# A change to a kernel

A Trainium2 kernel in raw Bass. Each change is traced through the code before it is run; then its result is given, and at the end why.

## The inputs

From the reference program:

~~~python
D_MODEL = 1024
BATCH = 1
SEQ = 2048
DEPTH = 1
D_MIX = D_MODEL
HG_HEADS = 4
HG_DK = 64
HG_DV = 64
HG_WIDTH = HG_HEADS * HG_DV
HG_CHUNK = 64
POOL_WINDOWS = (2, 4, 8, 16)
POOL_GROUPS = len(POOL_WINDOWS)
POOL_GDIM = 64
POOL_WIDTH = POOL_GROUPS * POOL_GDIM
ATT_HEADS = 8
ATT_KV_HEADS = 2
ATT_HDIM = 64
ATT_WIDTH = ATT_HEADS * ATT_HDIM
WINDOW = 128
ATT_BLOCK = WINDOW
D_FF = 2816
CONV_WIDTH = 3
EPS = 1e-6
IN_COLS = (HG_HEADS * HG_DK, HG_HEADS * HG_DK, HG_WIDTH, HG_WIDTH, POOL_WIDTH,
           ATT_WIDTH, ATT_KV_HEADS * ATT_HDIM, ATT_KV_HEADS * ATT_HDIM)
IN_SPLITS = tuple(int(s) for s in np.cumsum(IN_COLS)[:-1])
D_IN = sum(IN_COLS)
kernel_name = 'hymba_style_hybrid_block'
_drawn_inputs = setup_inputs
def setup_inputs(seed: int = 0) -> dict:
    key = jax.random.key(seed)
    ks = jax.random.split(key, 20)
    def nrm(k, shape, scale):
        return jax.random.normal(k, shape, jnp.float32) * scale
    return {
        'x': nrm(ks[0], (BATCH, SEQ, D_MODEL), 1.0),
        'c': nrm(ks[1], (BATCH, D_MODEL), 1.0),
        'w_ada': nrm(ks[2], (DEPTH, D_MODEL, 6 * D_MODEL), D_MODEL ** -0.5),
        'b_ada': nrm(ks[3], (DEPTH, 6 * D_MODEL), 0.01),
        'g_pre_mix': 1.0 + nrm(ks[4], (DEPTH, D_MODEL), 0.1),
        'g_post_mix': 1.0 + nrm(ks[5], (DEPTH, D_MODEL), 0.1),
        'w_in': nrm(ks[6], (DEPTH, D_MODEL, D_IN), D_MODEL ** -0.5),
        'hg_lb_logits': nrm(ks[7], (DEPTH, HG_HEADS * HG_DK), 1.0),
        'hg_norm': 1.0 + nrm(ks[8], (DEPTH, HG_DV), 0.1),
        'pool_w': nrm(ks[9], (DEPTH, POOL_GROUPS, POOL_GDIM, POOL_GDIM), POOL_GDIM ** -0.5),
        'pool_scale': 1.0 + nrm(ks[10], (DEPTH, POOL_WIDTH), 0.1),
        'attn_sinks': nrm(ks[11], (DEPTH, ATT_HEADS), 1.0),
        'w_out': nrm(ks[12], (DEPTH, D_MIX, D_MODEL), D_MIX ** -0.5),
        'g_pre_ffn': 1.0 + nrm(ks[13], (DEPTH, D_MODEL), 0.1),
        'g_post_ffn': 1.0 + nrm(ks[14], (DEPTH, D_MODEL), 0.1),
        'w_up': nrm(ks[15], (DEPTH, D_MODEL, 2 * D_FF), D_MODEL ** -0.5),
        'conv_w': nrm(ks[16], (DEPTH, CONV_WIDTH, 2 * D_FF), CONV_WIDTH ** -0.5),
        'conv_b': nrm(ks[17], (DEPTH, 2 * D_FF), 0.01),
        'w_down': nrm(ks[18], (DEPTH, D_FF, D_MODEL), D_FF ** -0.5),
    }
def setup_inputs(seed=0):
    import zlib
    import numpy as np
    out = dict(_drawn_inputs(seed))
    spreads = {}
    factors = {'b_ada': 3.644, 'attn_sinks': 8.0, 'conv_b': 8.0}
    for name, (base, spread) in spreads.items():
        noise = np.random.default_rng([zlib.crc32(name.encode()), seed]).standard_normal(out[name].shape)
        drawn = base * np.exp(spread * noise) if base else spread * noise
        out[name] = jnp.asarray(drawn.astype(out[name].dtype))
    for name, factor in factors.items():
        out[name] = (out[name] * factor).astype(out[name].dtype)
    return out
~~~

## The kernel

This version passes the check below. Parts that the changes do not touch are left out, as marked.

~~~python
import concourse.bass as bass
from concourse import mybir
from contextlib import ExitStack
P = 128
D = 1024
S = 2048
BT = 512
NB = S // BT
TT = BT // P
KD = D // P
DIN = 2048
FF = 2816
# ... lines 13 to 22 left out
UK = 8
RING = 4
IN_PAIRS = (2, 0, 4, 14, 6, 10, 12, 8)
U_IN, U_OUT = 16, 8
OFF_OUT = U_IN
OUT_K = ((4, 5), (6, 7), (0, 1), (2, 3))
NS = (2, 2, 2, 2, 3)
NF = len(NS)
LG = NF - 1
ST0 = tuple(sum(NS[:f]) for f in range(NF))
STEPS = sum(NS)
PRODUCTS = ("A11 B11", "A12 B21", "S1 T1", "S2 T2", "S4 B22", "S3 T3", "A22 T4")
# ... lines 35 to 81 stand in the diff
ADA_SETS = 6 * D // 512
# ... lines 83 to 88 left out
FILL = {0: (13, 4, 8), 1: (14, 0, 2), 2: (14, 2, 5), 3: (14, 5, 8), 4: (15, 0, 2), 5: (15, 2, 4), 6: (15, 4, 6), 7: (15, 6, 8)}
# ... lines 90 to 96 stand in the diff
    def __call__(self, ins):
        self.n += 1
        ins.then_inc(self.sem, 1)
        self.eng.wait_ge(self.sem, self.base + self.n)
def hymba_block(nc, x, c, w_ada, b_ada, g_pre_mix, g_post_mix, w_in, hg_norm, pool_w, pool_scale,
# ... lines 102 to 111 left out
    w_in_d = w_in.rearrange("l (k p) n -> p (l k) n", p=P)
# ... lines 113 to 119 stand in the diff
            return at.enter_context(nc.sbuf_tensor(name, shape, dt))
        def sem(name):
            return ctx.enter_context(nc.semaphore(name))
# ... lines 123 to 128 left out
        raw = sb("raw", [P, 2, UK, 256])
        slot_at = lambda v: wt[:, v, :, :, :] if v < RING else wt_more[:, v - RING, :, :, :]
        wh, wl = (lambda v: slot_at(v)[:, 0, :, :]), (lambda v: slot_at(v)[:, 1, :, :])
# ... lines 132 to 135 left out
        T32 = sb("T32", [P, 2, BT])
# ... lines 137 to 174 left out
        XN = sb("XN", [P, TT, D], fp32, nrm)
# ... lines 176 to 193 left out
        A = mb("A", [P, TT, HH, CH])
# ... lines 195 to 224 left out
        Y = fb("Y", [P, TT, D])
# ... lines 226 to 252 left out
        ps = ctx.enter_context(nc.psum_tensor("ps", [P, 8, 512], fp32))
        names = """ada0 ada1 ada2 ada3 ada4 ada5 ada6 ada7 ada8 ada9 ada_taken ada_col ident_ready params2 mod_read ab_ready next_loaded next_sq next_r raw0 raw1 w_hi w_lo unit_done ada_mm params const_ready stage_tr stage_taken cact_ready dg_ready
          g_mm g_taken x_loaded out_stored prep_r xn_ready prep_tr t32_ready t32_hi xn_high y_read t32_split acc_taken softplus logk k_ready qk_ready
          b_ready q_softplus q_sub q_exp q_ready bexp qe_ready kdd kdexp kd_ready lev_sub lev_exp z_ready level_mm level_taken
# ... lines 257 to 276 stand in the diff
            def rows(dst, p0, src, n):
                sp.dma_start(stage[p0:p0 + n, dst, :], src.rearrange("l (r q) -> (l r) q", q=P)).then_inc(s["params"], 16)
            def load(slot, src, kt):
                sp.dma_start(raw[:, slot, 0:kt, :], src).then_inc(s[f"raw{slot}"], 16)
            def load_ada(e, h):
                slot, _ = ada_use(e, h)
# ... lines 283 to 310 left out
                             pool_w[0, a:4 - a:3 - 2 * a, :, :].rearrange("g c d -> c g d")).then_inc(s["params2"], 16)
# ... lines 312 to 336 stand in the diff
                sp.dma_start(XR[:], x_d[ds(b * BT, BT), :].rearrange("(t p) d -> p t d", p=P))\
# ... lines 338 to 350 left out
            def first_block():
# ... lines 352 to 399 left out
                sp.wait_ge(s["prep_tr"], 16)
                for r in range(4):
# ... lines 402 to 415 stand in the diff
                        if 0 < f < LG and i == 0 and u == 3:
                            for r in range(4):
# ... lines 418 to 449 stand in the diff
# ... lines 450 to 454 left out
        def _(pool):
# ... lines 456 to 500 left out
            def low(n):
# ... lines 502 to 534 stand in the diff
# ... lines 535 to 540 left out
            def ada_rows(e):
                for h in range(2):
                    slot, use = ada_use(e, h)
# ... lines 544 to 568 left out
            def gate_rows(i):
                pe.wait_ge(s["dg_ready"], i + 1)
# ... lines 571 to 583 stand in the diff
                    mm(ps[:, bank, :], w, hTl[:, k, :], start=False, stop=False)
                    ins = mm(ps[:, bank, :], wl(slot)[:, k, :], hTh[:, k, :], start=False, stop=(k == KD - 1))
# ... lines 586 to 727 left out
                def tokens_g():
                    pe.wait_ge(s["acc_taken"], eb_ + 10)
                    token_major((5, 6), [two_tiles(UT, 0, g) for g in range(2)])
                for u in range(2 if first else 0, 6):
# ... lines 732 to 741 stand in the diff
# ... lines 742 to 903 left out
                for k in range(4, KD):
# ... lines 905 to 922 stand in the diff
                            pe.wait_ge(s["t32_ready"], tb + (4 + k + 1))
                            pe.wait_ge(s["acc_taken"], eb_ + (E_IN + k - 3))
# ... lines 925 to 929 left out
                def up_tile(n, k):
                    slot = slot_of(b, n)
                    mm(ps[:, 0, :], wh(slot)[:, k, :], hTh[:, k, :], start=(k == 0), stop=False)
                    mm(ps[:, 0, :], wl(slot)[:, k, :], hTh[:, k, :], start=False, stop=False)
                    pe.wait_ge(s["t32_split"], tb + (4 + k + 1))
# ... lines 935 to 942 stand in the diff
                            pe.wait_ge(s["t32_ready"], tb + 12)
                        elif q == 2:
                            pe.wait_ge(s["acc_taken"], eb_ + (E_IN + 4 * (ST0[f] + 1) + 2 + t + 1))
                        else:
                            name, count = evac(b, *((f - 1, 6), (f - 1, 1), None, (f, 0), (f, 2), (f, 3), (f, 5))[q], t)
                            pe.wait_ge(s[name], count)
                        tok = slice(t * P, t * P + P)
                        bank = BANK[q] + t
                        for k in range(2):
                            pe.wait_ge(s["p_ready"], b * (2 * STEPS) + (2 * (ST0[f] + k) + (1 if LEFT[q] < 3 else 2)))
                            h, l = pTh[:, k, LEFT[q], tok], pTl[:, k, LEFT[q], tok]
                            w_hi_, w_lo_ = (flat3(w(slot_of(b, n)))[:, k * 512:k * 512 + 512] for w in (wh, wl))
                            mm(ps[:, bank, :], h, w_hi_, start=(k == 0 and q < 3), stop=False, skip_group_check=True)
                            mm(ps[:, bank, :], l, w_hi_, start=False, stop=False, skip_group_check=True)
                            ins = mm(ps[:, bank, :], h, w_lo_, start=False, stop=(k == 1), skip_group_check=True)
                        if t == 0:
                            ins.then_inc(s["dn_tile"], 1)
                    ins.then_inc(s["unit_done"], 1)
                def hidden(k, t):
                    return tuple(y[:].rearrange("p i j n -> p (i j n)")[:, k * BT + t * P:k * BT + t * P + P] for y in (pTh, pTl))
# ... lines 963 to 973 stand in the diff
                                transposed(k, 4 + k % 4, range(TT)).then_inc(s["prep_tr"], 1)
                        free = None
                        weights(n)
                        if u < 4:
                            pe.wait_ge(s["p_ready"], b * (2 * STEPS) + (2 * ST0[LG] + DN_K[i][-1] + 1))
                            if u == 0:
# ... lines 980 to 986 stand in the diff
                            last_down_units()
# ... lines 988 to 994 stand in the diff
                        for i, n in enumerate(units):
                            for j, k in enumerate(DN_K[2 + i]):
                                h, l = hidden(k, t)
                                w_hi_, w_lo_ = (flat3(w(slot_of(b, n)))[:, j * 512:j * 512 + 512] for w in (wh, wl))
# ... lines 999 to 1007 left out
# ... lines 1008 to 1015 stand in the diff
# ... lines 1016 to 1021 left out
        def _(act):
# ... lines 1023 to 1052 left out
            for k in range(KD):
# ... lines 1054 to 1062 left out
                if k >= 2:
                    act.wait_ge(s["t32_split"], k - 1)
                act.activation(T32[:, k % 2, :], ps[:, 4 + k % 4, :], ACT.Identity, scale=AB[:, 0, 0, k:k + 1],
# ... lines 1066 to 1088 stand in the diff
                        i = ADA_AFTER[u] - ADA_PRE
                        act.wait_ge(s["ada_col"], ADA_PRE + i + 1)
                        act.activation(MOD[:, 16 + 4 * i:20 + 4 * i], ps[:, ADA_BANK, 0:4], ACT.Copy).then_inc(s["mod_read"], 1)
# ... lines 1092 to 1316 left out
                for u in (2, 3):
                    refill(OFF_OUT + U_OUT + u)
                def up_step(f, i):
# ... lines 1320 to 1330 stand in the diff
                    take_up(0)
# ... lines 1332 to 1340 left out
# ... lines 1341 to 1367 stand in the diff
# ... lines 1368 to 1374 left out
                for f in range(NF):
                    for i in range(NS[f]):
# ... lines 1377 to 1388 stand in the diff
                        step(act.activation(cv[:, t, :], Y[:, t, 0:512], ACT.Square, accum_out=oh[:, 0, t:t + 1]))
# ... lines 1390 to 1405 left out
        def _(dve):
            V = nc.vector
            tt, ts, stt = V.tensor_tensor, V.tensor_scalar, V.scalar_tensor_tensor
            pre_ = Steps(dve, s["dve_up"])
# ... lines 1410 to 1477 left out
# ... lines 1478 to 1483 stand in the diff
                    dve.wait_ge(s["prep_r"], b * TT + t + 1)
                    if t == TT - 1:
                        ts(XN[:, t, 0:P], ident[:], rs[:, 2, t:t + 1], None, ALU.mult).then_inc(s["xn_ready"], 1)
# ... lines 1487 to 1489 left out
                def split(q, k):
                    dve.wait_ge(s["t32_ready"], tb + (q + 1))
                    V.tensor_copy(hTh[:, k, :], T32[:, q % 2, :]).then_inc(s["t32_hi"], 1)
                    dve.wait_ge(s["t32_hi"], b * 20 + (q + 1))
                    tt(hTl[:, k, :], T32[:, q % 2, :], hTh[:, k, :].bitcast(fp32), ALU.subtract)\
                        .then_inc(s["t32_split"], 1)
# ... lines 1496 to 1687 left out
                n_pre = pre_.n
                def tile_done(ph, n, t):
# ... lines 1690 to 1696 stand in the diff
# ... lines 1697 to 1712 left out
# ... lines 1713 to 1745 stand in the diff
                            if last:
                                dve.wait_ge(s["y_added"], sums_ + (4 * n + t + 1))
                                step(tt(XN[:, t, n * 512:n * 512 + 512], y, G[:, 1, n * 512:n * 512 + 512], ALU.mult))
                                if n and t:
                                    finished(t - 1, slice(0, D))
                def up_step(f, i):
                    st_ = ST0[f] + i
# ... lines 1753 to 1770 left out
                    def token_half_sums():
# ... lines 1772 to 1775 left out
                        up(tt(s2, s1, a11, ALU.subtract))
                        tt(s4, a12, s2, ALU.subtract).then_inc(s["sums_ready"], 1)
# ... lines 1778 to 1790 stand in the diff
# ... lines 1791 to 1794 left out
                    if f == LG and i == 2 and not last:
                        dve.wait_ge(s["next_r"], b + 2)
                        for t in range(TT):
                            ts(XN[:, t, :], XN[:, t, :], rs[:, 0, t:t + 1], None, ALU.mult).then_inc(s["xn_ready"], 1)
                    conv(2)
# ... lines 1800 to 1813 stand in the diff
# ... lines 1814 to 1841 left out
~~~

## The check

Each version is built for the chip and then run in the instruction-level simulator with its race detector on. The run must end, and the outputs must be finite and agree with the reference within bounds. A version can fail by a data race, a semaphore race, a deadlock, NaN or inf, wrong values, a read of memory that it has not written, or a refusal by the build. The simulator fills memory that was never written with NaN and refuses most reads of bytes that still belong to an earlier tile.

## Change 1, to the kernel above

~~~diff
--- before.py
+++ after.py
@@ -35,47 +35,78 @@
 LEFT = (0, 2, 3, 4, 6, 5, 1)
 BANK = (4, 6, 2, 4, 2, 4, 4)
 DEST = ((2, 0), (2, 0), (0, 1), (2, 1), (2, 1), (0, 1), (0, 0))
-RAW_OF = (0, 1, 4, 0, 3, 2, 1)
-T_TURN = {2: 1, 5: 2, 3: 3, 6: 4}
+FINAL = {(2, 0): 1, (2, 1): 4, (0, 1): 5, (0, 0): 6}
+SUM_AT = {2: 0, 3: 3, 5: 2, 6: 1}
+SUM_TURN = {2: 1, 5: 2, 3: 3, 6: 4}
+SUMS = tuple(sorted(SUM_AT))
+QUARTER_OF = (0, 1, None, 4)
 COPIES, ADDS = (0, 2, 3, 6), (1, 4, 5)
-Y_SUMS = 2 * len(ADDS) + (LG - 1) * 14
-Y_ADDS = Y_SUMS + 8
-FINAL = {(2, 0): 1, (2, 1): 4, (0, 1): 5, (0, 0): 6}
 DN_K = ((0, 1), (2,), (3, 4), (5,))
-def sequence():
-    up, down, n = {}, {}, U_IN + U_OUT
-    for f in range(NF):
-        for i in range(NS[f]):
-            for u in range(4):
-                up[f, i, u], n = n, n + 1
-                if f and i == 0 and u == 1:
-                    down[f - 1] = n
-                    n += 7
-    down[LG] = n
-    return up, down, n + 8
-UP_UNIT, DN_UNIT, UNITS = sequence()
-assert UNITS % RING == 0
-UP_OF = {n: key for key, n in UP_UNIT.items()}
-DN_OF = {DN_UNIT[f] + q: (f, q) for f in range(LG) for q in range(7)}
+class Plan:
+    def __init__(self, per_group):
+        self.up, self.down, n = {}, {}, U_IN + U_OUT
+        for f in range(NF):
+            for i in range(NS[f]):
+                for u in range(4):
+                    self.up[f, i, u], n = n, n + 1
+                    if f and i == 0 and u == 1:
+                        self.down[f - 1] = n
+                        n += per_group
+        self.down[LG] = n
+        self.units = n + 8
+        self.up_of = {n: key for key, n in self.up.items()}
+        self.dn_of = {self.down[f] + q: (f, q) for f in range(LG) for q in range(per_group)}
+    def width(self, n):
+        return 512 * len(DN_K[(n - self.down[LG]) % 4]) if n >= self.down[LG] else 1024
+FIRST, REST = Plan(4), Plan(7)
+assert FIRST.units % RING == 0
+def row_of(n):
+    if n < U_IN + U_OUT:
+        return n
+    if n in FIRST.up_of:
+        return REST.up[FIRST.up_of[n]]
+    if n in FIRST.dn_of:
+        f, r = FIRST.dn_of[n]
+        return None if QUARTER_OF[r] is None else REST.down[f] + QUARTER_OF[r]
+    return REST.down[LG] + n - FIRST.down[LG]
+def kept(n):
+    return sum(row_of(m) is not None for m in range(n % RING, n + 1, RING))
 def pair_of(n):
-    if n in UP_OF:
-        f, i, u = UP_OF[n]
+    if n in FIRST.up_of:
+        f, i, u = FIRST.up_of[n]
         return (U_IN + U_OUT) // 2 + 2 * (ST0[f] + i) + u // 2, u % 2
-    if n >= DN_UNIT[LG]:
-        v = n - DN_UNIT[LG]
+    if n >= FIRST.down[LG]:
+        v = n - FIRST.down[LG]
         return (U_IN + U_OUT) // 2 + 2 * STEPS + v // 2, v % 2
     return n // 2, n % 2
-def width(n):
-    return 512 * len(DN_K[(n - DN_UNIT[LG]) % 4]) if n >= DN_UNIT[LG] else 1024
+def is_sum(n):
+    return n in REST.dn_of and REST.dn_of[n][1] in SUMS
 SLOTS = 6
 LATER = (4, 5, 0, 1, 2, 3)
 def slot_of(b, n):
-    return LATER[((b - 1) * UNITS + n) % SLOTS] if b else n % RING
+    return LATER[((b - 1) * REST.units + n) % SLOTS] if b else n % RING
+def fetched(b, n):
+    g = (b - 1) * REST.units + n
+    return sum(not is_sum(m) or m >= REST.units for m in range(g % SLOTS, g + 1, SLOTS))
+def stored(n):
+    return sum(is_sum(m) for m in range(n % SLOTS, n + 1, SLOTS))
+def before(b):
+    if not b:
+        return 0, 0, 0
+    return FIRST.units + (b - 1) * REST.units, Y_ADDS0 + (b - 1) * Y_ADDS, 6 * LG + (b - 1) * 7 * LG
+Y_SUMS0 = (LG - 1) * 8
+Y_ADDS0 = Y_SUMS0 + 8
+Y_SUMS = 2 * len(ADDS) + (LG - 1) * 14
+Y_ADDS = Y_SUMS + 8
 def evac(b, f, q, t):
+    y0 = before(b)[1]
+    if b == 0:
+        return ("y_copied", 4 * q + t + 1) if f == 0 else ("y_added", (f - 1) * 8 + 4 * q + t + 1)
     if f == 0:
-        name, of = ("y_copied", COPIES) if q in COPIES else ("y_added", ADDS)
-        return name, b * (8 if q in COPIES else Y_ADDS) + (2 * of.index(q) + t + 1)
-    return "y_added", b * Y_ADDS + (2 * len(ADDS) + (f - 1) * 14 + 2 * q + t + 1)
+        return ("y_copied", b * 8 + (2 * COPIES.index(q) + t + 1)) if q in COPIES else ("y_added", y0 + 2 * ADDS.index(q) + t + 1)
+    return "y_added", y0 + (2 * len(ADDS) + (f - 1) * 14 + 2 * q + t + 1)
+def final(b, t, n):
+    return evac(b, LG - 1, FINAL[t // 2 * 2, n], t % 2) if b else evac(b, LG - 1, n, t)
 E_IN = U_IN
 EVACS = E_IN + 4 * STEPS
 G_BANKS = (4, 7, 4, 7)
@@ -90,7 +121,8 @@
 def ada_use(e, h):
     slot = ADA_SLOT[e][h]
     return slot, sum(s == slot for p in ADA_SLOT[:e] for s in p) + 1
-ACT_STEPS, DVE_STEPS, UP_STEPS = 28, 76, 19 * sum(NS[:LG]) + 16 * NS[LG]
+ACT_STEPS, DVE_STEPS = 28, 76
+UP_STEPS0, UP_STEPS = 16 * STEPS, 19 * ST0[LG] + 16 * NS[LG]
 class Steps:
     def __init__(self, eng, sem, base=0):
         self.eng, self.sem, self.base, self.n = eng, sem, base, 0
@@ -113,7 +145,7 @@
     w_out_d = w_out.rearrange("l (k p) n -> p (l k) n", p=P)
     w_up_d = w_up.rearrange("l (k p) n -> p (l k) n", p=P)
     w_down_d = w_down.rearrange("l (k p) n -> p (l k) n", p=P)
-    split_w = nc.dram_tensor("split_w", [UNITS, P, 2, UK * P], fp32, kind="Internal").ap()
+    split_w = nc.dram_tensor("split_w", [REST.units, P, 2, UK * P], fp32, kind="Internal").ap()
     ctx = ExitStack()
     with ctx:
         def sb(name, shape, dt=fp32, at=ctx):
@@ -257,20 +289,22 @@
           tok_tr tok_taken dstate_mm state_ready pool_ready pool_mm intra_mm hgo_mm hgo_taken oss_ready or_ready g_softplus g_sub g_exp o_squared o_ready hgt_tr
           k_copied att_hi att_lo p_norm p_norm_a recip vd_ready p_masked s_mm row_max probs es_ready p_tr p_copied pv_mm tile_done half_ready premul fin_r fin_done conv_done gelu_done
           prod_ready sums_ready ph_ready p_ready y_added y_copied dn_tile t_added dq0 dq1 dq2 dq3 act_steps dve_steps dve_up act_ada pool_steps pe_fence dve_fence
-          kept0 kept1 kept2 kept3 pair0 pair1 pair2 pair3 pair4 pair5""".split()
+          kept0 kept1 kept2 kept3 sum0 sum1 sum2 sum3 sum4 sum5 pair0 pair1 pair2 pair3 pair4 pair5""".split()
         s = {n: sem(n) for n in names}
         hidden_at = lambda y, k: y[:].rearrange("p i j n -> p (i j n)")[:, k * BT:k * BT + BT]
         flat3 = lambda y: y.rearrange("p k n -> p (k n)")
-        def quarter(r):
-            return XN[:, r, :] if r < 4 else T32[:].rearrange("p a n -> p (a n)")
         def split_place(n):
-            hi, lo = (flat3(w(n % RING))[:, 0:width(n)] for w in (wh, wl))
-            if n in DN_OF:
-                return quarter(RAW_OF[DN_OF[n][1]]), hi, lo
+            width = FIRST.width(n)
+            hi, lo = (flat3(w(n % RING))[:, 0:width] for w in (wh, wl))
+            if n in FIRST.dn_of:
+                return XN[:, FIRST.dn_of[n][1], :], hi, lo
             pair, half = pair_of(n)
-            if n in UP_OF or n < OFF_OUT:
+            if n in FIRST.up_of or n < OFF_OUT:
                 return raw[:, pair % 2, :, half * P:half * P + P], wh(n % RING), wl(n % RING)
-            return flat3(raw[:, pair % 2, :, :])[:, half * 1024:half * 1024 + width(n)], hi, lo
+            return flat3(raw[:, pair % 2, :, :])[:, half * 1024:half * 1024 + width], hi, lo
+        def sum_place(n):
+            f, q = REST.dn_of[n]
+            return XN[:, SUM_AT[q], :], flat3(wh(slot_of(1, n))), flat3(wl(slot_of(1, n)))
         block = ctx.enter_context(nc.Block())
         @block.sync
         def _(sp):
@@ -312,25 +346,35 @@
             sp.wait_ge(s["ada_mm"], 1)
             load_set(4)
             sp.sem_inc(s["out_stored"], 64)
+            def both(slot):
+                return slot_at(slot).rearrange("p a k n -> p a (k n)").bitcast(fp32)
             def keep(n):
-                src = slot_at(n % RING).rearrange("p a k n -> p a (k n)").bitcast(fp32)
-                if width(n) == UK * P:
-                    sp.dma_start(split_w[n], src).then_inc(s[f"kept{n % RING}"], 16)
+                row, width = row_of(n), FIRST.width(n)
+                if row is None:
+                    return
+                if width == UK * P:
+                    sp.dma_start(split_w[row], both(n % RING)).then_inc(s[f"kept{n % RING}"], 16)
                 else:
-                    sp.dma_start(split_w[n][:, :, 0:width(n)], src[:, :, 0:width(n)]).then_inc(s[f"kept{n % RING}"], 16)
+                    sp.dma_start(split_w[row][:, :, 0:width], both(n % RING)[:, :, 0:width]).then_inc(s[f"kept{n % RING}"], 16)
+            def keep_sum(n):
+                slot, (f, q) = slot_of(1, n), REST.dn_of[n]
+                sp.wait_ge(s["w_lo"], FIRST.units + 4 * f + SUMS.index(q) + 1)
+                sp.dma_start(split_w[n], both(slot)).then_inc(s[f"sum{slot}"], 16)
             def fetch(b, n):
-                slot = slot_of(b, n)
+                slot, width = slot_of(b, n), REST.width(n)
                 if b == 1:
-                    sp.wait_ge(s[f"kept{n % RING}"], 16 * (n // RING + 1))
-                dst = slot_at(slot).rearrange("p a k n -> p a (k n)").bitcast(fp32)
-                if width(n) == UK * P:
-                    sp.dma_start(dst, split_w[n]).then_inc(s[f"pair{slot}"], 16)
+                    first_n = next(m for m in range(FIRST.units) if row_of(m) == n)
+                    sp.wait_ge(s[f"kept{first_n % RING}"], 16 * kept(first_n))
+                    if n >= SLOTS and is_sum(n - SLOTS):
+                        sp.wait_ge(s[f"sum{slot}"], 16 * stored(n - SLOTS))
+                if width == UK * P:
+                    sp.dma_start(both(slot), split_w[n]).then_inc(s[f"pair{slot}"], 16)
                 else:
-                    sp.dma_start(dst[:, :, 0:width(n)], split_w[n][:, :, 0:width(n)]).then_inc(s[f"pair{slot}"], 16)
+                    sp.dma_start(both(slot)[:, :, 0:width], split_w[n][:, :, 0:width]).then_inc(s[f"pair{slot}"], 16)
             def load_quarter(f, r):
                 par, half = r % 2, r // 2
                 j0 = 2 * ST0[f]
-                sp.dma_start(quarter(r).rearrange("p (k n) -> p k n", n=512),
+                sp.dma_start(XN[:, r, :].rearrange("p (k n) -> p k n", n=512),
                              w_down_d[:, j0 + par:j0 + 4:2, half * 512:half * 512 + 512]).then_inc(s[f"dq{r}"], 16)
             def load_x(b):
                 sp.wait_ge(s["pv_mm"], b * 8 + 8)
@@ -402,14 +446,14 @@
                     load_quarter(0, r)
                 def load_last(p):
                     rows_ = 2 * ST0[LG] + 3 * (p % 2)
-                    pair, _ = pair_of(DN_UNIT[LG] + 2 * p)
+                    pair, _ = pair_of(FIRST.down[LG] + 2 * p)
                     sp.dma_start(by512(flat3(raw[:, pair % 2, :, :])[:, 0:1536]),
                                  w_down_d[:, rows_:rows_ + 3, (p // 2) * 512:(p // 2) * 512 + 512]).then_inc(s[f"raw{pair % 2}"], 16)
-                for n in range(OFF_OUT + U_OUT, UNITS):
+                for n in range(OFF_OUT + U_OUT, FIRST.units):
                     sp.wait_ge(s["w_lo"], n + 1)
                     keep(n)
-                    if n in UP_OF:
-                        f, i, u = UP_OF[n]
+                    if n in FIRST.up_of:
+                        f, i, u = FIRST.up_of[n]
                         k = 2 * (ST0[f] + i) + u // 2 + 2
                         if u % 2:
                             load_up(k) if k < 2 * STEPS else load_last(k - 2 * STEPS)
@@ -418,32 +462,45 @@
                                 load_quarter(f, r)
                         if f == LG and i == 0 and u == 2:
                             load_next(0)
-                    elif n >= DN_UNIT[LG]:
-                        p = (n - DN_UNIT[LG]) // 2
-                        if n % 2 != DN_UNIT[LG] % 2 and p + 2 < 4:
+                    elif n >= FIRST.down[LG]:
+                        p = (n - FIRST.down[LG]) // 2
+                        if (n - FIRST.down[LG]) % 2 and p + 2 < 4:
                             load_last(p + 2)
                 for n in range(SLOTS):
                     if n < 2:
-                        sp.wait_ge(s["w_lo"], UNITS)
+                        sp.wait_ge(s["w_lo"], FIRST.units)
                     else:
-                        sp.wait_ge(s["unit_done"], UNITS + n - SLOTS + 1)
-                        sp.wait_ge(s[f"kept{n - 2}"], 4 * UNITS)
+                        sp.wait_ge(s["unit_done"], FIRST.units + n - SLOTS + 1)
+                        sp.wait_ge(s[f"kept{n - 2}"], 16 * kept(FIRST.units - SLOTS + n))
                     fetch(1, n)
                 store_out(0)
             def later_block(b, last):
-                ub_ = b * UNITS
+                ub_ = before(b)[0]
                 def refill(n):
+                    if b == 1 and is_sum(n):
+                        return
                     sp.wait_ge(s["unit_done"], ub_ + (n - SLOTS + 1))
                     fetch(b, n)
                 for u in range(SLOTS, OFF_OUT + SLOTS):
                     refill(u)
                 load_x(b)
-                for n in range(OFF_OUT + SLOTS, UNITS):
+                for n in range(OFF_OUT + SLOTS, REST.units):
                     refill(n)
-                    if n == UP_UNIT[LG, 0, 2] and not last:
+                    if b == 1 and is_sum(n - 2):
+                        keep_sum(n - 2)
+                    if n in REST.up_of and b == 1:
+                        f, i, u = REST.up_of[n]
+                        if f < LG and i == 0 and u == 2:
+                            if f:
+                                sp.wait_ge(s["w_lo"], FIRST.units + 4 * f)
+                            else:
+                                sp.wait_ge(s["prep_tr"], b * 16 + 16)
+                            for r in (0, 2, 3, 1):
+                                load_quarter(f, r)
+                    if n == REST.up[LG, 0, 2] and not last:
                         load_next(b)
                 for u in range(0 if last else SLOTS):
-                    sp.wait_ge(s["unit_done"], ub_ + (UNITS + u - SLOTS + 1))
+                    sp.wait_ge(s["unit_done"], ub_ + (REST.units + u - SLOTS + 1))
                     fetch(b + 1, u)
                 store_out(b, last)
             first_block()
@@ -502,33 +559,25 @@
                 src, hi, lo = split_place(n)
                 pool.wait_ge(s["w_hi"], n + 1)
                 pool.tensor_tensor(lo, src, hi.bitcast(fp32), ALU.subtract).then_inc(s["w_lo"], 1)
-            def differ(out_, a, c):
-                pool.tensor_tensor(quarter(out_), quarter(a), quarter(c), ALU.subtract).then_inc(s["t_added"], 1)
             pool.wait_ge(s["w_lo"], RING)
-            for n in range(RING, UNITS):
+            for n in range(RING, FIRST.units):
                 pool.wait_ge(s["unit_done"], n - RING + 1)
                 low(n)
-                if n in UP_OF and UP_OF[n][0] < LG and UP_OF[n][1:] == (1, 1):
-                    f = UP_OF[n][0]
-                    if f == 0:
-                        pool.wait_ge(s["t32_split"], 8 + 12)
-                    else:
-                        pool.wait_ge(s["w_lo"], DN_UNIT[f - 1] + 7)
-                    for r in (0, 2):
-                        pool.wait_ge(s[f"dq{r}"], 16 * (f + 1))
-                    differ(4, 2, 0)
-                    pool.wait_ge(s["dq3"], 16 * (f + 1))
-                    pool.wait_ge(s["t_added"], 4 * f + 1)
-                    differ(2, 3, 2)
-                if n in DN_OF and DN_OF[n][1] == 0:
-                    f = DN_OF[n][0]
-                    pool.wait_ge(s["w_lo"], n + 1)
-                    differ(0, 3, 4)
-                if n in DN_OF and DN_OF[n][1] == 3:
-                    f = DN_OF[n][0]
-                    pool.wait_ge(s["w_lo"], DN_UNIT[f] + 2)
-                    pool.wait_ge(s["t_added"], 4 * f + 3)
-                    differ(1, 1, 0)
+            def differ(f, turn, out_, a, c):
+                for r in (a, c):
+                    pool.wait_ge(s[f"dq{r}"], 16 * (LG + f + 1))
+                if turn > 1:
+                    pool.wait_ge(s["t_added"], 4 * f + turn - 1)
+                pool.tensor_tensor(XN[:, out_, :], XN[:, a, :], XN[:, c, :], ALU.subtract).then_inc(s["t_added"], 1)
+            for f in range(LG):
+                differ(f, 1, 0, 2, 0)
+                differ(f, 2, 2, 3, 2)
+                differ(f, 3, 3, 3, 0)
+                differ(f, 4, 1, 1, 3)
+                for j, q in enumerate(SUMS):
+                    src, hi, lo = sum_place(REST.down[f] + q)
+                    pool.wait_ge(s["w_hi"], FIRST.units + 4 * f + j + 1)
+                    pool.tensor_tensor(lo, src, hi.bitcast(fp32), ALU.subtract).then_inc(s["w_lo"], 1)
         @block.tensor
         def _(pe):
             mm, tr = nc.tensor.matmul, nc.tensor.transpose
@@ -571,13 +620,18 @@
                 mm(ps[:, G_BANKS[i], :], ones[:], DG(i),
                    start=True, stop=True).then_inc(s["g_mm"], 1)
             def one_block(b, first, last=False):
-                ub_, eb_, tb = b * UNITS, b * EVACS, b * 20 + 8
+                plan = FIRST if first else REST
+                ub_, eb_, tb = before(b)[0], b * EVACS, b * 20 + 8
                 def weights(n):
                     if first:
                         pe.wait_ge(s["w_hi"], n + 1)
                         pe.wait_ge(s["w_lo"], n + 1)
+                    elif b == 1 and is_sum(n):
+                        f, q = REST.dn_of[n]
+                        pe.wait_ge(s["w_hi"], FIRST.units + 4 * f + SUMS.index(q) + 1)
+                        pe.wait_ge(s["w_lo"], FIRST.units + 4 * f + SUMS.index(q) + 1)
                     else:
-                        pe.wait_ge(s[f"pair{slot_of(b, n)}"], 16 * (((b - 1) * UNITS + n) // SLOTS + 1))
+                        pe.wait_ge(s[f"pair{slot_of(b, n)}"], 16 * fetched(b, n))
                 def k_tile(slot, k, bank):
                     w = wh(slot)[:, k, :]
                     mm(ps[:, bank, :], w, hTh[:, k, :], start=(k == 0), stop=False)
@@ -732,10 +786,10 @@
                     if not first and u < 2:
                         pe.wait_ge(s["t32_ready"], tb - 1 + u)
                     if not first and u < 4:
-                        pe.wait_ge(s["y_added"], b * Y_ADDS - 8 + u + 1)
+                        pe.wait_ge(s["y_added"], before(b)[1] - 8 + u + 1)
                     unit(u)
                 if not first:
-                    pe.wait_ge(s["y_added"], b * Y_ADDS)
+                    pe.wait_ge(s["y_added"], before(b)[1])
                 unit(6, {3: tokens_v})
                 level(0, 2)
                 level(1, 2)
@@ -905,18 +959,18 @@
                     transposed(k, k, (TT - 1,)).then_inc(s["prep_tr"], 1)
                 def up_units(f, i, us):
                     for u in us:
-                        n, at = UP_UNIT[f, i, u], 4 * (ST0[f] + i) + u
+                        n, at = plan.up[f, i, u], 4 * (ST0[f] + i) + u
                         weights(n)
                         if f == 0:
                             pe.wait_ge(s["t32_ready"], tb + (4 + u + 1))
                         pe.wait_ge(s["acc_taken"], eb_ + (E_IN + at - 3))
-                        if f and i == 0 and u >= 2:
+                        if f and i == 0 and u >= 2 and not first:
                             name, count = evac(b, f - 1, 4, u - 2)
                             pe.wait_ge(s[name], count)
                         for k in range(KD):
                             k_tile(slot_of(b, n), k, u)
                 def first_two_up_units():
-                    n = UP_UNIT[0, 0, 0]
+                    n = plan.up[0, 0, 0]
                     for k in range(KD + 1):
                         if k < 2:
                             weights(n + k)
@@ -935,8 +989,33 @@
                     ins = mm(ps[:, 0, :], wh(slot)[:, k, :], hTl[:, k, :], start=False, stop=(k == KD - 1))
                     if k == KD - 1:
                         ins.then_inc(s["unit_done"], 1)
+                def plain_half(f, half):
+                    units = [FIRST.down[f] + 2 * half + par for par in range(2)]
+                    for i in range(2):
+                        for par, n in enumerate(units):
+                            if i == 0:
+                                weights(n)
+                            pe.wait_ge(s["p_ready"], 2 * (ST0[f] + i) + par + 1)
+                            w_hi_, w_lo_ = (flat3(w(n % RING))[:, i * 512:i * 512 + 512] for w in (wh, wl))
+                            for t in range(TT):
+                                if i == 0 and par == 0:
+                                    if half:
+                                        name, count = evac(0, f, 0, t)
+                                    elif f:
+                                        name, count = evac(0, f - 1, 1, t)
+                                    else:
+                                        name, count = "t32_ready", tb + 12
+                                    pe.wait_ge(s[name], count)
+                                h, l = hidden(2 * i + par, t)
+                                mm(ps[:, 4 + t, :], h, w_hi_, start=(i == 0 and par == 0), stop=False)
+                                mm(ps[:, 4 + t, :], l, w_hi_, start=False, stop=False)
+                                ins = mm(ps[:, 4 + t, :], h, w_lo_, start=False, stop=(i == 1 and par == 1))
+                                if i == 1 and par == 1 and t < TT - 1:
+                                    ins.then_inc(s["dn_tile"], 1)
+                            if i == 1:
+                                ins.then_inc(s["unit_done"], 1)
                 def down_unit(f, q):
-                    n = DN_UNIT[f] + q
+                    n = REST.down[f] + q
                     weights(n)
                     for t in range(2):
                         if q < 2 and f == 0:
@@ -963,11 +1042,11 @@
                 def last_down():
                     late = 1 if first else 0
                     for u in range(8):
-                        i, n = u % 4, DN_UNIT[LG] + u
+                        i, n = u % 4, plan.down[LG] + u
                         if not last and u in (0, 1 + late, 2 + late):
                             if u == 0:
                                 pe.wait_ge(s["xn_ready"], b * 8 + 12)
-                                pe.wait_ge(s["y_added"], b * Y_ADDS + Y_SUMS)
+                                pe.wait_ge(s["y_added"], before(b)[1] + (Y_SUMS0 if first else Y_SUMS))
                             for k in range(4) if u == 0 else (2 * (u - late) + 2, 2 * (u - late) + 3):
                                 if k >= 4:
                                     pe.wait_ge(s["t32_ready"], tb + (12 + k - 3))
@@ -980,7 +1059,7 @@
                                 free = ("acc_taken", eb_ + EVACS - 3)
                         elif u == 4:
                             if last:
-                                pe.wait_ge(s["y_added"], b * Y_ADDS + Y_SUMS)
+                                pe.wait_ge(s["y_added"], before(b)[1] + (Y_SUMS0 if first else Y_SUMS))
                             else:
                                 pe.wait_ge(s["t32_ready"], tb + 20)
                         elif u == 6 and last:
@@ -988,7 +1067,7 @@
                             break
                         product_tm(n, u // 4, DN_K[i], 1, hidden, i == 0, i == 3, free)
                 def last_down_units():
-                    units = [DN_UNIT[LG] + u for u in (6, 7)]
+                    units = [plan.down[LG] + u for u in (6, 7)]
                     for n in units:
                         weights(n)
                     for t in range(TT):
@@ -1008,8 +1087,8 @@
                 up_units(0, 1, range(4))
                 for f in range(1, NF):
                     up_units(f, 0, (0, 1))
-                    for q in range(7):
-                        down_unit(f - 1, q)
+                    for q in range(2 if first else 7):
+                        plain_half(f - 1, q) if first else down_unit(f - 1, q)
                     up_units(f, 0, (2, 3))
                     for i in range(1, NS[f]):
                         up_units(f, i, range(4))
@@ -1066,23 +1145,31 @@
                                bias=AB[:, 0, 1, k:k + 1]).then_inc(s["t32_ready"], 1)
             high(3)
             def one_block(b, first, last=False):
-                ub_, eb_, tb = b * UNITS, b * EVACS, b * 20 + 8
+                plan = FIRST if first else REST
+                ub_, eb_, tb = before(b)[0], b * EVACS, b * 20 + 8
                 step = Steps(act, s["act_steps"], b * ACT_STEPS)
                 def refill(n):
-                    if n >= UNITS or not first:
+                    if n >= FIRST.units or not first:
                         return
                     act.wait_ge(s["unit_done"], n - RING + 1)
-                    act.wait_ge(s[f"kept{n % RING}"], 16 * (n // RING))
-                    if n in DN_OF:
-                        f, q = DN_OF[n]
-                        if q in T_TURN:
-                            act.wait_ge(s["t_added"], 4 * f + T_TURN[q])
-                        else:
-                            act.wait_ge(s[f"dq{RAW_OF[q]}"], 16 * (f + 1))
+                    act.wait_ge(s[f"kept{n % RING}"], 16 * kept(n - RING))
+                    if n in FIRST.dn_of:
+                        f, r = FIRST.dn_of[n]
+                        act.wait_ge(s[f"dq{r}"], 16 * (f + 1))
                     else:
                         pair, _ = pair_of(n)
                         act.wait_ge(s[f"raw{pair % 2}"], 16 * (pair // 2 + 1))
                     high(n)
+                def sum_high(n):
+                    if b != 1 or not is_sum(n):
+                        return
+                    f, q = REST.dn_of[n]
+                    src, hi, _ = sum_place(n)
+                    act.wait_ge(s["unit_done"], ub_ + (n - SLOTS + 1))
+                    if is_sum(n - SLOTS):
+                        act.wait_ge(s[f"sum{slot_of(1, n)}"], 16 * stored(n - SLOTS))
+                    act.wait_ge(s["t_added"], 4 * f + SUM_TURN[q])
+                    act.activation(hi, src, ACT.Copy).then_inc(s["w_hi"], 1)
                 def modulation(u):
                     if first and u in ADA_AFTER:
                         ada_take(ADA_AFTER[u])
@@ -1320,11 +1407,12 @@
                     st_ = ST0[f] + i
                     m, jb = b * (4 * STEPS) + 4 * st_, b * (2 * STEPS) + 2 * st_
                     def take_up(u):
-                        n = UP_UNIT[f, i, u]
+                        n = plan.up[f, i, u]
                         act.wait_ge(s["unit_done"], ub_ + (n + 1))
                         act.wait_ge(s["conv_done"], m + (u + 1))
                         act.activation(ub[:, u, 2:], ps[:, u, :], ACT.Copy).then_inc(s["acc_taken"], 1)
                         refill(n + RING)
+                        sum_high(n + SLOTS)
                     def gelu(u):
                         act.wait_ge(s["conv_done"], m + (4 + u + 1))
                         act.activation(cv[:, u, :], cv[:, u, :], ACT.Gelu_apprx_tanh).then_inc(s["gelu_done"], 1)
@@ -1341,27 +1429,29 @@
                     if f == LG and i == NS[LG] - 1:
                         act.preload_act_table_set("natural_log_exp_and_others")
                     flat = lambda y: y.rearrange("p a n -> p (a n)")
-                    if f == LG:
+                    if f == LG or first:
                         for u in range(2):
                             act.wait_ge(s["prod_ready"], jb + (u + 1))
                             act.activation(hidden_at(pTh, 2 * i + u), flat(P32[:, 2 * u:2 * u + 2, :]), ACT.Copy).then_inc(s["ph_ready"], 1)
                         return
                     act.wait_ge(s["prod_ready"], jb + 2)
                     act.activation(flat(pTh[:, i, 0:3, :]), flat(P32[:, 1:4, :]), ACT.Copy).then_inc(s["ph_ready"], 1)
-                    act.wait_ge(s["sums_ready"], b * ST0[LG] + (st_ + 1))
+                    act.wait_ge(s["sums_ready"], (b - 1) * ST0[LG] + (st_ + 1))
                     act.activation(flat(pTh[:, i, 3:7, :]), flat(P32[:, 4:8, :]), ACT.Copy).then_inc(s["ph_ready"], 1)
                 def down(f):
-                    for q in range(7):
-                        n = DN_UNIT[f] + q
-                        for t in range(2 if f == 0 and q in COPIES else 0):
-                            if t:
+                    for q in range(4 if first else 7):
+                        n = plan.down[f] + q
+                        copied = (range(TT) if q % 2 else ()) if first else range(2 if q in COPIES else 0)
+                        for t in copied if f == 0 else ():
+                            if t == len(copied) - 1:
                                 act.wait_ge(s["unit_done"], ub_ + (n + 1))
                             else:
-                                act.wait_ge(s["dn_tile"], b * (7 * LG) + (7 * f + q + 1))
-                            t0, half = DEST[q]
-                            act.activation(Y[:, t0 + t, half * 512:half * 512 + 512], ps[:, BANK[q] + t, :],
+                                act.wait_ge(s["dn_tile"], before(b)[2] + (q // 2 * 3 + t + 1 if first else q + 1))
+                            t0, half = (0, q // 2) if first else DEST[q]
+                            act.activation(Y[:, t0 + t, half * 512:half * 512 + 512], ps[:, (4 if first else BANK[q]) + t, :],
                                            ACT.Copy).then_inc(s["y_copied"], 1)
                         refill(n + RING)
+                        sum_high(n + SLOTS)
                 def next_squares():
                     act.wait_ge(s["next_loaded"], b * 16 + 32)
                     act.wait_ge(s["t32_split"], tb + 12)
@@ -1377,12 +1467,12 @@
                         up_step(f, i)
                 for u in range(4):
                     if u:
-                        refill(DN_UNIT[LG] + u + RING)
+                        refill(plan.down[LG] + u + RING)
                     for k in (range(4), (4, 5), (6, 7), ())[u] if not last else ():
                         prep(0, k)
                         if k == 1:
-                            refill(DN_UNIT[LG] + RING)
-                sums_ = b * Y_ADDS + Y_SUMS
+                            refill(plan.down[LG] + RING)
+                sums_ = before(b)[1] + (Y_SUMS0 if first else Y_SUMS)
                 if last:
                     for t in range(TT):
                         act.wait_ge(s["y_added"], sums_ + t + 1)
@@ -1478,6 +1568,7 @@
             for a in range(2):
                 pre_(ts(corr[:, a, :], corr[:, a, :], wcol[:, a:a + 1], 1.0, ALU.mult, ALU.max))
             def one_block(b, first, last=False):
+                plan = FIRST if first else REST
                 eb_, tb = b * EVACS, b * 20 + 8
                 step = Steps(dve, s["dve_steps"], b * DVE_STEPS)
                 def normalise(t):
@@ -1690,7 +1781,7 @@
                     if t < TT - 1:
                         dve.wait_ge(s["tile_done"], b * 12 + (6 * ph + 3 * n + t + 1))
                     else:
-                        dve.wait_ge(s["unit_done"], b * UNITS + ((DN_UNIT[LG] if ph else OFF_OUT) + 4 * n + 4))
+                        dve.wait_ge(s["unit_done"], before(b)[0] + ((plan.down[LG] if ph else OFF_OUT) + 4 * n + 4))
                 for t in range(TT):
                     dve.wait_ge(s["half_ready"], b * (2 * TT + 1) + t + 1)
                     tt(XN[:, t, 0:512], ps[:, t, :], G[:, 0, 0:512], ALU.mult).then_inc(s["premul"], 1)
@@ -1713,33 +1804,45 @@
                 normalise(TT - 1)
                 for k in range(KD):
                     split(4 + k, k)
-                up = Steps(dve, s["dve_up"], b * UP_STEPS + n_pre)
+                up = Steps(dve, s["dve_up"], (UP_STEPS0 + (b - 1) * UP_STEPS if b else 0) + n_pre)
                 def finished(t, part):
                     dve.wait_ge(s["fin_r"], b * 2 * TT + TT + t + 1)
                     stt(XT[:, t, part], XN[:, t, part], rs[:, 3, t:t + 1], XT[:, t, part], ALU.mult, ALU.add)\
                         .then_inc(s["fin_done"], 1)
                 def down(f):
+                    if first:
+                        for half in range(2 if f else 0):
+                            for t in range(TT):
+                                if t == TT - 1:
+                                    dve.wait_ge(s["unit_done"], FIRST.down[f] + 2 * half + 2)
+                                else:
+                                    dve.wait_ge(s["dn_tile"], 6 * f + 3 * half + t + 1)
+                                name, count = evac(0, f - 1, half, t)
+                                dve.wait_ge(s[name], count)
+                                y = Y[:, t, half * 512:half * 512 + 512]
+                                tt(y, y, ps[:, 4 + t, :], ALU.add).then_inc(s["y_added"], 1)
+                        return
                     for q in range(7):
                         for t in range(0 if f == 0 and q in COPIES else 2):
                             if t:
-                                dve.wait_ge(s["unit_done"], b * UNITS + (DN_UNIT[f] + q + 1))
+                                dve.wait_ge(s["unit_done"], before(b)[0] + (REST.down[f] + q + 1))
                             else:
-                                dve.wait_ge(s["dn_tile"], b * (7 * LG) + (7 * f + q + 1))
-                            before = max((g, p) for g in range(LG) for p in range(7) if DEST[p] == DEST[q] and (g, p) < (f, q))
-                            name, count = evac(b, *before, t)
+                                dve.wait_ge(s["dn_tile"], before(b)[2] + (7 * f + q + 1))
+                            last_sum = max((g, p) for g in range(LG) for p in range(7) if DEST[p] == DEST[q] and (g, p) < (f, q))
+                            name, count = evac(b, *last_sum, t)
                             dve.wait_ge(s[name], count)
                             t0, half = DEST[q]
                             y = Y[:, t0 + t, half * 512:half * 512 + 512]
                             tt(y, y, ps[:, BANK[q] + t, :], ALU.add).then_inc(s["y_added"], 1)
                 def last_down():
-                    sums_ = b * Y_ADDS + Y_SUMS
+                    sums_ = before(b)[1] + (Y_SUMS0 if first else Y_SUMS)
                     if not last:
                         for k in range(KD):
                             split(12 + k, k)
                     for n in range(2):
                         for t in range(TT):
                             tile_done(1, n, t)
-                            name, count = evac(b, LG - 1, FINAL[t // 2 * 2, n], t % 2)
+                            name, count = final(b, t, n)
                             dve.wait_ge(s[name], count)
                             y = Y[:, t, n * 512:n * 512 + 512]
                             tt(y, y, ps[:, 4 * n + t, :], ALU.add).then_inc(s["y_added"], 1)
@@ -1778,13 +1881,13 @@
                     def hidden_low(part):
                         dve.wait_ge(s["ph_ready"], jb + (part + 1))
                         flat_ = lambda y: y.rearrange("p a n -> p (a n)")
-                        if f == LG:
+                        if f == LG or first:
                             k = 2 * i + part
                             tt(hidden_at(pTl, k), flat_(P32[:, 2 * part:2 * part + 2, :]), hidden_at(pTh, k).bitcast(fp32),
                                ALU.subtract).then_inc(s["p_ready"], 1)
                             return
                         if part:
-                            dve.wait_ge(s["sums_ready"], b * ST0[LG] + (st_ + 1))
+                            dve.wait_ge(s["sums_ready"], (b - 1) * ST0[LG] + (st_ + 1))
                         of = slice(3, 7) if part else slice(0, 3)
                         tt(flat_(pTl[:, i, of, :]), flat_(P32[:, of.start + 1:of.stop + 1, :]),
                            flat_(pTh[:, i, of, :].bitcast(fp32)), ALU.subtract).then_inc(s["p_ready"], 1)
@@ -1800,14 +1903,14 @@
                     gated(0)
                     conv(3)
                     gated(1)
-                    if f < LG:
+                    if f < LG and not first:
                         token_half_sums()
                     hidden_low(0)
                     hidden_low(1)
                 for f in range(NF):
                     for i in range(NS[f]):
                         up_step(f, i)
-                assert up.n == UP_STEPS, up.n
+                assert up.n == (UP_STEPS if b else UP_STEPS0), up.n
                 last_down()
                 if last:
                     for h in range(2):
~~~

### Trace

1. Hunks in order.
 - Constants: two plans replace one sequence, with `FIRST = Plan(4)` and `REST = Plan(7)`. New helpers are `row_of`, `kept`, `is_sum`, `fetched`, `stored`, `before` and `final`.
 - Step counts split into `UP_STEPS0` and `UP_STEPS`; `split_w` gets `REST.units` rows; semaphores `sum0..sum5` are added.
 - Places: quarters live in `XN[:, r, :]` only, and T32 is no longer one of them. `sum_place` names an XN quarter and a weight slot.
 - SP: `keep` skips some rows; `keep_sum`, new fetch waits, and `load_quarter` in block 1 are added.
 - Pool: `differ` moves to block 1, followed by low parts of the sums.
 - PE: `plain_half` on banks 4..7 in the first block; `weights` waits for sums.
 - ACT: `sum_high`; first-block copies are per half.
 - DVE: first-block adds per half; hidden layout is plain when `first`.

2. Unit numbers. FIRST: 24 + 44 + 16 + 8 = 92, and 92 % 4 = 0. REST: 24 + 44 + 28 + 8 = 104. REST has down[0]=34, down[1]=49, down[2]=64, down[3]=79, up[4,0,2]=86, down[4]=96. Sums are 36,37,39,40; 51,52,54,55; 66,67,69,70; 81,82,84,85.

3. Are the sums the right matrices? Turn 1 writes quarter 0 = B12-B11 = T1; turn 2 writes quarter 2 = B22-B12 = T3; turn 3 writes quarter 3 = B22-T1 = T2; turn 4 writes quarter 1 = B21-T2 = T4. `SUM_AT = {2: 0, 3: 3, 5: 2, 6: 1}` matches. `QUARTER_OF = (0, 1, None, 4)` keeps B11, B21, B22. The values agree with the old scheme.

4. First block down. Quarter r holds rows j0+par and j0+par+2; `hidden(2 * i + par, t)` pairs row j0+2i+par with it. `p_ready` waits 2(ST0+i)+par+1, the matching half. The split layout `P32[:, 2 * u:2 * u + 2, :]` fits the old Strassen layout too: `DEST[0]` is token half 1, so A11 is P32[1]. The writer of P32 is left out, but this reading is consistent.

5. PSUM banks 4..7: half 1 waits `evac(0, f, 0, t)`, and half 0 of f waits `evac(0, f - 1, 1, t)`. For f=0, half 0, ACT makes `y_copied` 1..4 from `dn_tile` 1..3 and `unit_done` 36. For f=3, half 1, DVE waits dn_tile 22..24 and `unit_done` 74. Totals: dn_tile 24 = `6 * LG`; y_added 24 before the last down = `Y_SUMS0`, then 32 = `Y_ADDS0`. `before(1)` gives (92, 32, 24). The removed bank 2,3 wait had no first-block writer left.

6. Is a quarter replaced before it is split in the first block? Quarters for f load after `w_lo` of up[f,0,3], later than all four units of down[f-1]. Pool runs in unit order, so this closes.

7. Slot reuse and stores. `kept(n - RING)` counts only issued stores. Fetch(1,0) and (1,1) wait w_lo 92; fetch(1,2) waits unit_done 89 and kept0 for unit 88. Sum 36 is stored at SP trip 38, and fetch(1,42), same slot, waits `stored(36)`. The last, 85, is covered by fetch(1,91). Thus block 2 reads completed rows. `fetched` leaves out exactly the block-1 sums.

8. Can the block-1 chain deadlock? SP at n=26 loads quarters after prep_tr 32, having already fetched 24..26, and PE's transposes come before its unit 24. Pool waits dq0 at 80 (four first-block loads plus one). ACT makes sum 36 after unit 30, 37 after 31, 39 after 33, 40 after 34. SP's trip 41 waits w_lo 96, which needs sum 40, which needs unit 34, already fetched. Middle trip f=2: sum 70 follows unit 64, and trip 71 waits w_lo 104 for f=3 quarters. No cycle.

9. Pool hazards: turns 2..4 wait `t_added`, so a core never depends on queue order. Each low part waits `w_hi`, whose ACT copy waited on t_added. Hi and lo are written as before by ACT and Pool, SBUF to SBUF, which is legal.

10. Who next overwrites XN after the sums? For f = 1, 2, 3 the reload is guarded by `sp.wait_ge(s["w_lo"], FIRST.units + 4 * f)`, all four sums of f-1. For the group after f=3, the overwriter is `load_next(1)`, called `if n == REST.up[LG, 0, 2] and not last`. DVE later scales `XN[:, t, :]` in place after `next_r`, so the next block's x lies in XN. Safety would need w_lo at 92+16 = 108.

11. SP at n=86 by hand: `refill(86)` waits unit_done 92+81, so unit 80 is done. `keep_sum(84)` waits w_lo 92+12+2+1 = 107. Then comes `load_next(1)`. Sum 85 (f=3, q=6) sits in `XN[:, 1, :]`; Pool's subtract of it gives w_lo 108. SP waits for that only in `keep_sum(85)` at n=87, after the load was issued.

12. Does another wait order it? Unit 80 is q=1 and needs no sum 85; w_lo 107 comes from Pool's preceding instruction, so it says nothing of the next. Fetch 86 waits its kept row; unit 80 is no sum. ACT's hi copy of 85 only needs unit 79 and t_added 16. The body of `load_next` is left out, but it is untouched and old later blocks had no sums to guard; waits on the transposes or earlier stores would be met already. The Trainium skill's DMA page says that DMA engines do not wait on semaphores: any semaphore wait happens on the issuing sequencer before dispatch. The Pool read and DMA write of XN quarter 1 are thus unordered by every printed line.

13. Remaining: `UP_STEPS0` = 16·11, as no token sums run in block 0; `sums_ready` uses b-1 likewise. Space does not grow in SBUF. These counts hold.

14. Forecast: the arithmetic and most handshakes balance. The fault met first should be block 1's load of the next x over XN while Pool (and possibly ACT) still may read T4 of group 3: one w_lo count short, 107 against 108. The residual doubt is the unprinted body of `load_next`.

Verdict before the run: it fails with a data race (chance of passing: 27 in 100).

### Result

The version failed with a data race.

~~~text
RaceCondition: Single-core race (core 0)
WRITE(XN) without proper synchronization with prior op READ(XN) which is Pool instruction #183, but this WRITE is only synchronized with Pool instructions through #182. The current op is SDMA packets on HWDGE queue of SP (qSPDynamicHW) engines 0,1,2,3,4,5,6,7,8,9,10,11,12,13,14,15 (#291 on engine 0).
Prior Instruction I-1604 :  PL TensorTensor wait:S[w_hi]>=108 out=[dt.float32r@wt_more_set+3072:[[4096, 128], [1, 1024]]] in=[dt.float32@XN_set+1024:[[4096, 128], [1, 1024]], dt.float32@wt_more_set+2048:[[4096, 128], [1, 1024]]] op=AluOpType.subtract  update:S[w_lo]++1
Current Instruction I-623 :  SP DMACopy wait:S[prep_tr]>=32 out=[dt.float32@XN_set:[[4096, 128], [1024, 4], [1, 1024]]] in=[dt.float32@in_x_dram_set+1048576:[[1024, 128], [131072, 4], [1, 1024]]] queue=qSPDynamicHW mode=Copy oob_is_err=True cce_op=AluOpType.bypass single_packet=False ant_dge_precooked=True  update:S[next_loaded]+=16
~~~

## Trying a fix

Step 11 of the trace found this fault: I-1604, Pool's low part of sum 85, reads `XN[:, 1, :]` and brings `w_lo` to 108, while I-623, the copy of `load_next(1)`, is ordered only through Pool instruction 182, count 107.

~~~diff
--- before.py
+++ after.py
@@ -499,4 +499,6 @@
                                 load_quarter(f, r)
                     if n == REST.up[LG, 0, 2] and not last:
+                        if b == 1:
+                            sp.wait_ge(s["w_lo"], FIRST.units + 4 * LG)
                         load_next(b)
                 for u in range(0 if last else SLOTS):
~~~

Count 108 covers Pool's last read of XN and, through `w_hi`, ACT's copy. Sum 85 needs only unit 79, the quarters loaded at trip 71 and its turn, so SP can wait at trip 86 without a cycle, provided ACT's left-out call of `next_squares` comes after `down(3)`, as is likely. No count moves. The remaining risk is a second fault in blocks 2 and 3, which the stopped run may have hidden. Chance of passing: 86 in 100.

The patched version passed the check.

The run confirms the cause and, through all blocks of the check, shows no second fault; the patched version was not run on a chip. The patch cures the fault with the order that Pool's last read needs. It gives up the overlap of that read with `load_next(1)`, and `fetch` of unit 87 now waits behind it as well. The forecast's proviso on `next_squares` guessed at left-out lines; the run shows no deadlock.

## Why change 1 failed

The deciding rule comes from the message and the code: a DMA write over bytes that another engine's instructions read needs a wait that reaches the last of those readers, not the reader before it. Before the change only the first block held down quarters in XN, and there `sp.wait_ge(s["w_lo"], n + 1)` preceded `load_next(0)`, after Pool's unit-ordered reads. On a chip, DMA and Pool are independent, so T4 could be overwritten mid-read; no run on a chip shows that harm.

The trace in hindsight. Steps 10 and 11 hold and decided the case. Step 12 rested on the left-out body of `load_next`; the message bears it out, since it shows no wait on the copy that reaches Pool's last read. The possible ACT race in step 14 is not separately reported, and the added wait covers it in the patched version, because Pool waits for ACT's copy through `w_hi`. Step 4 leaned on the unprinted writer of P32; the patched version's pass supports its reading in the simulator.

To carry over. When a buffer gains a use in a later phase, find every DMA that refills it there, including calls the diff leaves alone, and check that its waits, directly or through other waits, reach the last read of the old bytes on every engine that reads them, rather than the read before it.
